# Starting the output projection inside the pointwise product: rearranged SBUF and PSUM pool lifetimes, ordered weight loads and a deferred switch to the back-end pools

A Trainium2 kernel in Tile, reviewed for correctness before it was run.

## The reference

~~~python
import jax, jax.numpy as jnp
from jax import lax
import numpy as np
D_MODEL = 4096
BATCH = 1
SEQ = 256
DEPTH = 1
D_MIX = D_MODEL
HEAD_DIM = 128
W_A = 3 * D_MIX // 8
W_B = 5 * D_MIX // 16
W_C = D_MIX - W_A - W_B
H_A = W_A // HEAD_DIM
H_B = W_B // HEAD_DIM
CONV_WIDTH = 31
CHUNK = 128
POOL_WINDOWS = (2, 4, 8, 16)
N_POOL_GROUPS = len(POOL_WINDOWS)
C_GROUP = W_C // N_POOL_GROUPS
EPS = 1e-6
COL_WIDTHS = (W_A, W_A, W_A, W_B, W_B, W_B, W_C, W_C)
P_IN = 3 * W_A + 3 * W_B + 2 * W_C
SPLITS = (W_A, 2 * W_A, 3 * W_A, 3 * W_A + W_B, 3 * W_A + 2 * W_B, 3 * W_A + 3 * W_B, 3 * W_A + 3 * W_B + W_C)
kernel_name = "hybrid_conv_gmlp_pool_parallel_heads"
def _rmsnorm(x, g):
    xf = x.astype(jnp.float32)
    r = lax.rsqrt(jnp.mean(xf * xf, axis=-1, keepdims=True) + EPS)
    return (xf * r * g.astype(jnp.float32)).astype(x.dtype)
def _layernorm(x, g, b):
    xf = x.astype(jnp.float32)
    mu = jnp.mean(xf, axis=-1, keepdims=True)
    var = jnp.mean(jnp.square(xf - mu), axis=-1, keepdims=True)
    y = (xf - mu) * lax.rsqrt(var + EPS) * g.astype(jnp.float32) + b.astype(jnp.float32)
    return y.astype(x.dtype)
def _conformer_conv_branch(a_val, a_glu, conv_w, conv_b, ln_g, ln_b, pw):
    h = a_val * jax.nn.sigmoid(a_glu)
    h = lax.conv_general_dilated(
        h, conv_w[:, None, :].astype(h.dtype), window_strides=(1,),
        padding=[(CONV_WIDTH - 1, 0)],
        dimension_numbers=("NWC", "WIO", "NWC"),
        feature_group_count=h.shape[-1]) + conv_b
    h = jax.nn.silu(_layernorm(h, ln_g, ln_b))
    return h @ pw
def _gmlp_chunk_branch(u, v, ln_g, ln_b, ws, bias):
    b, s, c = v.shape
    u = jax.nn.gelu(u)
    v = _layernorm(jax.nn.gelu(v), ln_g, ln_b)
    vc = v.reshape(b, s // CHUNK, CHUNK, H_B, HEAD_DIM)
    ws_causal = jnp.tril(ws)
    sp = jnp.einsum('hpq,bnqhd->bnphd', ws_causal, vc) + bias.T[None, None, :, :, None]
    return u * sp.reshape(b, s, c)
def _pool_branch(c_in, c_w, c_scale):
    b, s, c = c_in.shape
    cf = c_in.astype(jnp.float32)
    cs = jnp.cumsum(cf, axis=1)
    count = jnp.arange(1, s + 1, dtype=jnp.float32)[:, None]
    diffs = []
    for gi, w in enumerate(POOL_WINDOWS):
        sl = slice(gi * C_GROUP, (gi + 1) * C_GROUP)
        csg = cs[..., sl]
        lag = jnp.pad(csg, ((0, 0), (w, 0), (0, 0)))[:, :s]
        mean = (csg - lag) / jnp.minimum(count, float(w))
        diffs.append(mean - cf[..., sl])
    d = jnp.stack(diffs, axis=2).astype(c_in.dtype)
    y = jnp.einsum('bsgc,gcd->bsgd', d, c_w).reshape(b, s, c)
    return y * c_scale
def setup_inputs(seed: int = 0) -> dict:
    key = jax.random.key(seed)
    ks = jax.random.split(key, 20)
    f32 = jnp.float32
    nrm = lambda k, shape, scale: jax.random.normal(k, shape, f32) * scale
    return {
        "x": nrm(ks[0], (BATCH, SEQ, D_MODEL), 1.0),
        "norm_g": 1.0 + nrm(ks[1], (DEPTH, D_MODEL), 0.02),
        "w_in": nrm(ks[2], (DEPTH, D_MODEL, P_IN), D_MODEL ** -0.5),
        "conv_w": nrm(ks[3], (DEPTH, CONV_WIDTH, W_A), CONV_WIDTH ** -0.5),
        "conv_b": nrm(ks[4], (DEPTH, W_A), 0.02),
        "a_ln_g": 1.0 + nrm(ks[5], (DEPTH, W_A), 0.02),
        "a_ln_b": nrm(ks[6], (DEPTH, W_A), 0.02),
        "a_pw": nrm(ks[7], (DEPTH, W_A, W_A), W_A ** -0.5),
        "b_ln_g": 1.0 + nrm(ks[8], (DEPTH, W_B), 0.02),
        "b_ln_b": nrm(ks[9], (DEPTH, W_B), 0.02),
        "b_ws": nrm(ks[10], (DEPTH, H_B, CHUNK, CHUNK), CHUNK ** -0.5),
        "b_bias": 1.0 + nrm(ks[11], (DEPTH, H_B, CHUNK), 0.02),
        "c_w": nrm(ks[12], (DEPTH, N_POOL_GROUPS, C_GROUP, C_GROUP), C_GROUP ** -0.5),
        "c_scale": 1.0 + nrm(ks[13], (DEPTH, W_C), 0.1),
        "w_out": nrm(ks[14], (DEPTH, D_MIX, D_MODEL), D_MIX ** -0.5),
        "final_g": 1.0 + nrm(ks[15], (D_MODEL,), 0.02),
    }
def reference(x, norm_g, w_in, conv_w, conv_b, a_ln_g, a_ln_b, a_pw, b_ln_g, b_ln_b,
              b_ws, b_bias, c_w, c_scale, w_out, final_g):
    for l in range(DEPTH):
        h = _rmsnorm(x, norm_g[l])
        proj = h @ w_in[l]
        a_val, a_glu, a_gate, b_u, b_v, b_gate, c_in, c_gate = jnp.split(proj, SPLITS, axis=-1)
        ya = _conformer_conv_branch(a_val, a_glu, conv_w[l], conv_b[l], a_ln_g[l], a_ln_b[l], a_pw[l])
        ya = ya * jax.nn.silu(a_gate)
        yb = _gmlp_chunk_branch(b_u, b_v, b_ln_g[l], b_ln_b[l], b_ws[l], b_bias[l])
        yb = yb * jax.nn.silu(b_gate)
        yc = _pool_branch(c_in, c_w[l], c_scale[l])
        yc = yc * jax.nn.silu(c_gate)
        y = jnp.concatenate([ya, yb, yc], axis=-1) @ w_out[l]
        x = x + y
    return _rmsnorm(x, final_g)
_first_inputs = setup_inputs
def setup_inputs(seed=0):
    import zlib
    import numpy as np
    out = dict(_first_inputs(seed))
    spreads = {}
    factors = {'norm_g': 4.441,
     'conv_b': 33.108,
     'a_ln_g': 64.0,
     'a_ln_b': 64.0,
     'b_ln_g': 44.379,
     'b_ln_b': 40.729,
     'b_bias': 31.315,
     'final_g': 7.997,
     'c_scale': 4.339}
    for name, (base, spread) in spreads.items():
        noise = np.random.default_rng([zlib.crc32(name.encode()), seed]).standard_normal(out[name].shape)
        drawn = base * np.exp(spread * noise) if base else spread * noise
        out[name] = __import__('jax').numpy.asarray(drawn.astype(out[name].dtype))
    for name, factor in factors.items():
        out[name] = (out[name] * factor).astype(out[name].dtype)
    return out
_narrow_inputs = setup_inputs
def setup_inputs(seed=0):
    out = dict(_narrow_inputs(seed))
    wider = {'a_ln_g': 8.74,
     'a_ln_b': 9.02,
     'b_ln_g': 5.36,
     'b_ln_b': 5.35,
     'b_bias': 5.15,
     'c_scale': 5.21,
     'final_g': 3.18}
    for name, times in wider.items():
        mean = out[name].mean()
        out[name] = (mean + times * (out[name] - mean)).astype(out[name].dtype)
    return out
_drawn_inputs = setup_inputs
def setup_inputs(seed=0):
    import zlib
    import numpy as np
    out = dict(_drawn_inputs(seed))
    spreads = {}
    factors = {}
    for name, (base, spread) in spreads.items():
        noise = np.random.default_rng([zlib.crc32(name.encode()), seed]).standard_normal(out[name].shape)
        drawn = base * np.exp(spread * noise) if base else spread * noise
        out[name] = __import__('jax').numpy.asarray(drawn.astype(out[name].dtype))
    for name, factor in factors.items():
        out[name] = (out[name] * factor).astype(out[name].dtype)
    return out
~~~

## The kernel before

This version passed the check below.

Parts that the change does not touch are left out, as marked.

~~~python
from collections import deque
from contextlib import ExitStack
import numpy as np
import concourse.bass as bass
import concourse.tile as tile
from concourse import mybir
from concourse._compat import with_exitstack
F32 = mybir.dt.float32
F32R = mybir.dt.float32r
AF = mybir.ActivationFunctionType
ALU = mybir.AluOpType
PSUM = bass.MemoryType.PSUM
P = 128
D = 4096
S = 256
W_A, W_B, W_C = 1536, 1280, 1280
TA, TB, TC = W_A // P, W_B // P, W_C // P
KT = D // P
TAPS = 31
PAD = TAPS - 1
CPAD = 16
POOL_WINDOWS = (2, 4, 8, 16)
EPS = 1e-6
GELU_C = 0.044715
GELU_S = 1.5957691216057308
SUB = 1024
HELD = 5
TOKENS_AT = 28
WARM = 10
ISSUE_ORDER = mybir.DependencyInfo(mybir.DependencyClass.NoSync, mybir.DependencyReason.DATA)
OFF = np.cumsum([0, W_A, W_A, W_A, W_B, W_B, W_B, W_C, W_C])
FIRST = [(n, int(OFF[i]) + m * P, 4, m) for m in range(0, TA, 4) for n, i in (("a_val", 0), ("a_glu", 1))]
V_COL = int(OFF[4])
V_CHUNKS = [(0, 512), (512, 512), (1024, 256)]
REST = [
    ("b_u", int(OFF[3]), TB, 0),
    ("b_gate", int(OFF[5]), TB, 0),
    ("c_in", int(OFF[6]), TC, 0),
    ("c_gate", int(OFF[7]), TC, 0),
    ("a_gate", int(OFF[2]), TA, 0),
]
def tiles_of(sections):
    return [(name, first + i, col + i * P) for name, col, n, first in sections for i in range(n)]
def groups_of(sections):
    t = tiles_of(sections)
    return [t[i : i + 4] for i in range(0, len(t), 4)]
C_BLOCKS = {0: [0, 1, 2], 1: [0, 1, 2], 2: [0, 1, 2, 3, 4], 3: [2, 3, 4], 4: [2, 3, 4]}
C_PIECES = [[0, 1], [2], [3, 4]]
FIRST_X = [2, 4, 4, 4, 6, 6, 6]
FIRST_W = [[512, 512, 1024], [1024, 1024], [1024, 1024]]
C_GROUP = W_C // len(POOL_WINDOWS)
OUT_BLOCKS = [0, 1, 2, 3, 4, 5, 6, 7]
PAIRED = [1, 3, 5, 6, 8, 10, 11, 13]
PN = 0
PCW = PN + KT
PCB = PCW + TA * TAPS
PLG = PCB + TA
PLB = PLG + TA
PCS = PLB + TA
NPAR = PCS + TC
@with_exitstack
def trunk(ctx: ExitStack, tc: tile.TileContext, x, xt, params, w1, wv, w2, w_pw, w_c, w_o, wst, bbias, blg, blb, fg, out):
    nc = tc.nc
    const = ctx.enter_context(tc.tile_pool(name="const", bufs=1))
    acts = ctx.enter_context(tc.tile_pool(name="acts", bufs=1))
    front_ctx = ExitStack()
    weights = {"pool": front_ctx.enter_context(tc.tile_pool(name="wpool", bufs=1)), "raw": 4, "parts": 3}
    ps_acc = front_ctx.enter_context(tc.tile_pool(name="ps_acc", bufs=6, space=PSUM))
    ps_aux = front_ctx.enter_context(tc.tile_pool(name="ps_aux", bufs=2, space=PSUM))
    def raw_tile(name):
        return weights["pool"].tile([P, 2048], F32, tag="raw", name=name, bufs=weights["raw"])
    def f32(ap):
        return ap.bitcast(F32)
    CREDIT = 1100
    urgent, slow = deque(), deque()
    credit, clock, asleep, last_split, last_load = [0], [0], {}, [], []
    def traced():
        return nc.cur_bb.bb.instructions
    def step(q, task):
        at = len(traced())
        try:
            n = next(task)
            if n < 0:
                asleep[task] = clock[0] - n
            else:
                credit[0] -= n
        except StopIteration:
            q.remove(task)
        if q is slow and last_split:
            for ins in traced()[at:]:
                if ins.engine == mybir.EngineType.DVE:
                    tc.add_manual_dep(ins, last_split[0].name, ISSUE_ORDER, reason="no sooner than its share")
    def run_one():
        for q in (urgent, slow):
            for task in q:
                if asleep.get(task, 0) <= clock[0]:
                    step(q, task)
                    return True
                if q is urgent:
                    break
        return False
    def run_beside():
        clock[0] += 1
        credit[0] = min(credit[0] + CREDIT, 2 * CREDIT)
        while credit[0] > 0 and run_one():
            pass
    def finish(task):
        while task in slow:
            step(slow, task)
    def finish_all():
        while urgent or slow:
            clock[0] += 1
            run_one()
    def ew(n, mode=1):
        return int(65 + n / 0.96 / mode)
    def ew3(n):
        return int(130 + n / 0.96)
    E = ew(S)
    WAIT = -3
    AHEAD = 2
    pending = deque()
    def use_next():
        hi, lo, use = pending.popleft()
        use(hi, lo)
    def feed(hi, lo, use):
        pending.append((hi, lo, use))
        if len(pending) > AHEAD:
            use_next()
    def drain():
        while pending:
            use_next()
    class Source:
        def __init__(self, ap, order=None):
            self.ap, self.at = ap, 0
            self.order = deque(order or [])
        def load(self, n, parts=None):
            t = raw_tile("w_raw")
            at = 0
            if self.order:
                self.at = self.order.popleft() * P * 2048
            for w in parts or [n]:
                src = self.ap[self.at : self.at + P * w].rearrange("(p n) -> p n", p=P)
                nc.sync.dma_start(out=t[:, at : at + w], in_=src)
                last_load[:] = traced()[-1:]
                self.at += P * w
                at += w
            return t
    def split(raw, parts=1):
        n = raw.shape[-1]
        hi, lo = [weights["pool"].tile([P, SUB], F32R, tag=t, name=f"w_{t}", bufs=weights["parts"]) for t in ("hi", "lo")]
        for i in range(parts):
            w = slice(i * n // parts, (i + 1) * n // parts)
            nc.scalar.copy(out=hi[:, w], in_=raw[:, w])
            nc.vector.tensor_tensor(out=lo[:, w], in0=raw[:, w], in1=f32(hi[:, w]), op=ALU.subtract)
        last_split[:] = traced()[-1:]
        return hi, lo
    def stream(source, n_k, width, use):
        nk = SUB // width
        per = 2 * nk
        for k0 in range(0, n_k, per):
            raw = source.load(per * width)
            for j in range(0, per, nk):
                hi, lo = split(raw[:, j * width : (j + nk) * width])
                feed(
                    hi.rearrange("p (k w) -> p k w", k=nk),
                    lo.rearrange("p (k w) -> p k w", k=nk),
                    lambda h, l, k=k0 + j: use(k, nk, h, l),
                )
                run_beside()
    par = const.tile([P, NPAR], F32, name="par")
    nc.scalar.dma_start(out=par[:, :KT], in_=params[:, :KT])
    src_w1, src_wv, src_w2 = Source(w1), Source(wv), Source(w2)
    ones = const.tile([P, P], F32, name="ones")
    nc.gpsimd.memset(ones, 1.0)
    ident = const.tile([P, P], F32, name="ident")
    nc.gpsimd.memset(ident, 0.0)
# ... lines 177 to 179 left out
    recip = const.tile([P, CPAD], F32, name="recip")
    for t in range(CPAD):
        nc.gpsimd.memset(recip[:, t : t + 1], 1.0 / (t + 1))
    r_tok = const.tile([P, 2], F32, name="r_tok")
    bias = const.tile([P, TB], F32, name="bias")
    tmp_ctx = ExitStack()
    tmp = tmp_ctx.enter_context(tc.tile_pool(name="tmp", bufs=1))
    def small(name, shape, bufs=2):
        return tmp.tile(shape, F32, tag=name, name=name, bufs=bufs)
    def rsqrt(out_ap, a, n, tag):
        s = small(f"{tag}_s", [P, n], 1)
        nc.scalar.activation(out=s, in_=a, func=AF.Sqrt)
        y = small(f"{tag}_y", [P, n], 1)
        nc.vector.reciprocal(out=y, in_=s)
# ... lines 194 to 197 left out
    warm_ps = ps_aux.tile([P, 512], F32, name="ps_aux")
    for _ in range(WARM):
        nc.tensor.matmul(warm_ps[:, :P], lhsT=ones, rhs=ones, start=True, stop=True)
    warm = const.tile([P, 1], F32, name="warm")
    nc.scalar.activation(out=warm, in_=ones[:, :1], func=AF.Sigmoid)
    def act_tile():
        return acts.tile([P, 2, 2, P], F32R, tag="act", name="act", bufs=KT)
    def by_token(ap):
        return ap.rearrange("p (c t) -> p c t", c=2)
    def to_act(src, scale=None):
        t = act_tile()
        src = by_token(src)
        if scale is None:
            nc.scalar.copy(out=t[:, :, 0], in_=src)
            nc.vector.tensor_tensor(out=t[:, :, 1], in0=src, in1=f32(t[:, :, 0]), op=ALU.subtract)
        else:
            nc.scalar.activation(out=t[:, :, 0], in_=src, func=AF.Copy, scale=scale)
            nc.vector.scalar_tensor_tensor(
                out=t[:, :, 1], in0=src, scalar=scale, in1=f32(t[:, :, 0]), op0=ALU.mult, op1=ALU.subtract
            )
        return t
    xhl = []
    def load_xt(k0, n):
        raw = raw_tile("x_raw")
        src = xt[k0 * P * S : (k0 + n) * P * S].rearrange("(p n) -> p n", p=P)
        nc.sync.dma_start(out=raw[:, : n * S], in_=src)
        for j in range(n):
            k = k0 + j
            xhl.append(to_act(raw[:, j * S : (j + 1) * S], par[:, PN + k : PN + k + 1]))
    def turned(rows, m):
        ps = ps_aux.tile([P, 512], F32, name="ps_aux")
# ... lines 229 to 231 left out
    def token_factors():
        ssq = small("ssq_x", [P, 2, 2], 1)
        for c in range(2):
            for h in range(2):
                raw = raw_tile("x_rows")
                nc.sync.dma_start(out=raw, in_=x[c * P : (c + 1) * P, h * 2048 : (h + 1) * 2048])
                nc.scalar.activation(out=raw, in_=raw, func=AF.Square, accum_out=ssq[:, c, h : h + 1])
                yield -2
        a = small("a_x", [P, 2], 1)
        nc.vector.tensor_tensor(out=a, in0=ssq[:, :, 0], in1=ssq[:, :, 1], op=ALU.add)
        nc.vector.tensor_scalar(out=a, in0=a, scalar1=1.0 / D, scalar2=EPS, op0=ALU.mult, op1=ALU.add)
        yield -1
        rsqrt(r_tok, a, 2, "rv")
        yield -1
    def rows_product(ps, c, hi, lo, act, i, w0, w, f, l):
        hi, lo = [a[:, i, w0 : w0 + w] if len(a.shape) == 3 else a[:, i] for a in (hi, lo)]
        nc.tensor.matmul(ps[:, :w], lhsT=act[:, c, 0], rhs=hi, start=f, stop=False)
        nc.tensor.matmul(ps[:, :w], lhsT=act[:, c, 0], rhs=lo, start=False, stop=False)
        nc.tensor.matmul(ps[:, :w], lhsT=act[:, c, 1], rhs=hi, start=False, stop=l)
    def project_rows(source, rhs, w, evacuate, done=None):
        acc = []
        n_k = len(rhs)
        def use(k0, nk, hi, lo):
            for c in range(2):
                if k0 == 0:
                    acc.append(ps_acc.tile([P, 512], F32, name="ps_acc"))
                for i in range(nk):
                    k = k0 + i
                    rows_product(acc[c], c, hi, lo, rhs[k], i, 0, w, k == 0, k == n_k - 1)
            if k0 + nk == n_k:
                evacuate(acc)
            if done:
                done(k0 + nk)
        stream(source, n_k, w, use)
    mid_ctx = ExitStack()
    mid = mid_ctx.enter_context(tc.tile_pool(name="mid", bufs=1))
    c_a = mid.tile([P, TA, S], F32, name="c_a")
    u_b = mid.tile([P, 2, W_B], F32, name="u_b")
    v = mid.tile([P, 2, W_B], F32, tag="m2", name="v")
    ws_sb = mid.tile([P, W_B], F32, tag="m3", name="ws_sb")
    h_a = mid.tile([P, TA, PAD + S], F32, tag="m1", name="h_a")
    late, tasks = {}, {}
    nc.gpsimd.memset(h_a[:, :, :PAD], 0.0)
    def r_of(c):
        return r_tok[:, c : c + 1]
    def normed(out_ap, pss, o, w):
        for c in range(2):
            nc.scalar.activation(out=out_ap[:, c], in_=pss[c][:, o : o + w], func=AF.Copy, scale=r_of(c))
    def sigmoid_of(z, **kw):
        s = small("s", [P, 512], 5)[:, : z.shape[-1]]
        nc.scalar.activation(out=s, in_=z, func=AF.Sigmoid, **kw)
        return s
    def to_channels(rows, out_of, n):
        for m in range(0, n, 2):
            ps = ps_aux.tile([P, 512], F32, name="ps_aux")
            for i in range(2):
# ... lines 288 to 293 left out
    def post_val(pss, col, o, w):
        late["hv"] = small("hv", [P, 2, 512], 1)
        normed(late["hv"], pss, o, w)
        yield 0
    def post_glu(pss, col, o, w):
        hv = late["hv"]
        for c in range(2):
            s = sigmoid_of(pss[c][:, o : o + w], scale=r_of(c))
# ... lines 302 to 305 left out
        first = col // P
        yield from to_channels(hv, lambda m: h_a[:, first + m : first + m + 2, PAD:], w // P)
        slow.append(conv_a(first))
    def gelu(z, n):
        q = small("s", [P, 512], 5)[:, :n]
        nc.scalar.activation(out=q, in_=z, func=AF.Square)
        yield 0
        nc.vector.tensor_scalar(out=q, in0=q, scalar1=GELU_C, scalar2=1.0, op0=ALU.mult, op1=ALU.add)
        nc.vector.tensor_tensor(out=q, in0=q, in1=z, op=ALU.mult)
        yield ew(n, 2) + ew(n)
        nc.scalar.activation(out=q, in_=q, func=AF.Sigmoid, scale=GELU_S)
        yield 0
        nc.vector.tensor_tensor(out=z, in0=z, in1=q, op=ALU.mult)
# ... lines 319 to 324 left out
    def post_v(pss, col, o, w):
# ... lines 326 to 329 left out
        if col + w == W_B:
            slow.appendleft(norm_v())
    def silu(out_ap, ps, c):
        s = sigmoid_of(ps, scale=r_of(c))
        yield 0
        nc.vector.scalar_tensor_tensor(
            out=s if out_ap is None else out_ap, in0=ps, scalar=r_of(c), in1=s, op0=ALU.mult, op1=ALU.mult
        )
        yield ew3(ps.shape[-1])
        return s
    def post_b_gate(pss, col, o, w):
        for c in range(2):
            s = yield from silu(None, pss[c][:, o : o + w], c)
            z = u_b[:, c, col : col + w]
            nc.vector.tensor_tensor(out=z, in0=z, in1=s, op=ALU.mult)
            yield ew(w)
    def post_c_in(pss, col, o, w):
        if "c" not in late:
            finish(tasks["mix"])
            late["c"] = mid.tile([P, TC, CPAD + S], F32, tag="m2", name="c_in")
            late["c_gate"] = mid.tile([P, 2, W_C], F32, tag="m3", name="c_gate")
            nc.gpsimd.memset(late["c"][:, :, :CPAD], 0.0)
        rows = small("hv", [P, 2, 512], 1)
        normed(rows[:, :, :w], pss, o, w)
        yield -1
        first = col // P
        yield from to_channels(rows, lambda m: late["c"][:, first + m : first + m + 2, CPAD:], w // P)
        if col + w == W_C:
            tasks["pool"] = pool_c()
            slow.append(tasks["pool"])
    def post_c_gate(pss, col, o, w):
        for c in range(2):
            yield from silu(late["c_gate"][:, c, col : col + w], pss[c][:, o : o + w], c)
    def post_a_gate(pss, col, o, w):
        if "a_gate" not in late:
            late["a_gate"] = mid.tile([P, 2, W_A], F32, tag="m1", name="a_gate")
        for c in range(2):
            yield from silu(late["a_gate"][:, c, col : col + w], pss[c][:, o : o + w], c)
    POST = {
        "a_val": post_val,
        "a_glu": post_glu,
        "b_u": post_u,
        "b_v": post_v,
        "b_gate": post_b_gate,
        "c_in": post_c_in,
        "c_gate": post_c_gate,
        "a_gate": post_a_gate,
    }
    def sections_of(group):
        out = []
        for name, m, _ in group:
            if out and out[-1][0] == name:
                out[-1][2] += P
            else:
                out.append([name, m * P, P])
        return out
    def evacuate_in(chunk):
        def evacuate(pss):
            while len(urgent) > 3:
                clock[0] += 1
                run_one()
            o = 0
            for name, col, w in chunk:
                urgent.append(POST[name](pss, col, o, w))
                o += w
        return evacuate
    def conv_a(first):
        for m0 in (first, first + 2):
            for j in range(TAPS):
                for m in (m0, m0 + 1):
                    w = par[:, PCW + m * TAPS + j : PCW + m * TAPS + j + 1]
                    src = h_a[:, m, j : j + S]
                    if j == 0:
                        nc.vector.tensor_scalar(
# ... lines 404 to 409 left out
                yield 2 * ew3(S)
        if first + 4 == TA:
            tasks["norm_a"] = norm_a()
            slow.append(tasks["norm_a"])
    def over_channels(acc):
        ps = ps_aux.tile([P, 512], F32, name="ps_aux")
        nc.tensor.matmul(ps[:, :S], lhsT=ones, rhs=acc, start=True, stop=True)
        return ps[:, :S]
    def norm_a():
        acc = small("ln_acc", [P, S], 1)
        nc.vector.tensor_tensor(out=acc, in0=c_a[:, 0], in1=c_a[:, 1], op=ALU.add)
        yield E
        for m in range(2, TA):
            nc.vector.tensor_tensor(out=acc, in0=acc, in1=c_a[:, m], op=ALU.add)
            yield E
        yield WAIT
        ps = over_channels(acc)
        yield WAIT
        mu = small("ln_mu", [P, S], 1)
        nc.scalar.activation(out=mu, in_=ps, func=AF.Copy, scale=1.0 / W_A)
        yield E
        acc2 = small("ln_acc", [P, S], 1)
        for m in range(TA):
            nc.vector.tensor_tensor(out=c_a[:, m], in0=c_a[:, m], in1=mu, op=ALU.subtract)
            yield E
            s = acc2 if m == 0 else small("s", [P, 512], 5)[:, :S]
            nc.scalar.activation(out=s, in_=c_a[:, m], func=AF.Square)
            yield E
            if m:
# ... lines 439 to 442 left out
        a = small("ln_mu", [P, S], 1)
        nc.scalar.activation(out=a, in_=ps, func=AF.Copy, scale=1.0 / W_A, bias=EPS)
        yield E
        rs = small("ln_rs", [P, S], 1)
# ... lines 447 to 484 left out
    def mix_b():
        for h in range(TB):
            at = slice(h * P, (h + 1) * P)
            ps = ps_aux.tile([P, 512], F32, name="ps_aux")
# ... lines 489 to 534 left out
    def first_group():
        acc = [ps_acc.tile([P, 512], F32, name="ps_acc") for _ in range(2)]
        def use(k0, nk, hi, lo):
            order = [(i, c) for i in range(nk) for c in range(2)]
            for i, c in order:
# ... lines 540 to 544 left out
        for k0 in range(0, KT, 4):
# ... lines 546 to 549 left out
            for j in (0, 2):
                hi, lo = split(raw[:, j * 512 : (j + 2) * 512], parts=2 if k0 + j == 0 else 1)
                feed(
                    hi.rearrange("p (k w) -> p k w", k=2),
                    lo.rearrange("p (k w) -> p k w", k=2),
                    lambda h, l, k=k0 + j: use(k, 2, h, l),
                )
                run_beside()
            if k0 == TOKENS_AT:
                nc.sync.dma_start(out=par[:, KT:], in_=params[:, KT:])
                nc.sync.dma_start(out=bias, in_=bbias.rearrange("(h p) -> p h", p=P), allow_slow_non_contiguous=True)
                urgent.append(token_factors())
    first_group()
    for group in first[1:]:
# ... lines 564 to 568 left out
    )
    for c0, w in V_CHUNKS:
        project_rows(src_wv, xhl, w, evacuate_in([("b_v", c0, w)]))
    hl = {}
    def convert(k_done):
        while len(hl) < k_done:
            i = len(hl)
            if i < TA:
                if i == 0:
                    finish(tasks["norm_a"])
                hl[i] = to_act(c_a[:, i])
            elif i < TA + TC:
                if i == TA:
                    finish(tasks["pool"])
                hl[i] = to_act(late["c"][:, i - TA, CPAD:])
            else:
                hl[i] = to_act(turned(u_b, i - TA - TC))
            credit[0] -= E
    rest = groups_of(REST)
    for gi, group in enumerate(rest):
        if gi == 5:
            tasks["mix"] = mix_b()
            slow.append(tasks["mix"])
        project_rows(src_w2, xhl, 512, evacuate_in(sections_of(group)), convert if gi == len(rest) - 1 else None)
    drain()
    h_hl, d_hl, yb = [[hl[i] for i in r] for r in (range(TA), range(TA, TA + TC), range(TA + TC, KT))]
    ya, yc = [], []
    def convert_a(m0, m1):
        for m in range(m0, m1):
            ya.append(to_act(turned(late["a_gate"], m)))
            yield E
    def convert_c(m0, m1):
        for m in range(m0, m1):
            yc.append(to_act(turned(late["c_gate"], m), par[:, PCS + m : PCS + m + 1]))
            yield ew3(S)
    def load_c(half, g):
        at = half * P * 2176
        raw = raw_tile("w_raw")
        t = raw[:, : 3 * C_GROUP].rearrange("p (k n) -> p k n", k=3)
        own = w_c[at + g * P * 1408 : at + g * P * 1408 + P * 768].rearrange("(p m k n) -> p m k n", p=P, m=2, k=3)
        shared = w_c[at + P * 768 : at + P * 1408].rearrange("(p k n) -> p k n", p=P, k=5)
        for m in range(2):
            nc.sync.dma_start(out=t[:, :, g * 64 + m * P : g * 64 + (m + 1) * P], in_=own[:, m])
        nc.sync.dma_start(out=t[:, :, (1 - g) * 256 : (1 - g) * 256 + 64], in_=shared[:, 2 * g : 2 * g + 3, g * 64 : g * 64 + 64])
        return raw[:, : 3 * C_GROUP]
    def use_c(hi, lo, half, g):
        at = (2 * half + g) * C_GROUP
        for c in range(2):
            ps = ps_acc.tile([P, 512], F32, name="ps_acc")
            for i in range(3):
                rows_product(ps, c, hi, lo, d_hl[5 * half + 2 * g + i], i, 0, C_GROUP, i == 0, i == 2)
            z = late["c_gate"][:, c, at : at + C_GROUP]
            nc.vector.tensor_tensor(out=z, in0=z, in1=ps[:, :C_GROUP], op=ALU.mult)
        credit[0] -= 2 * ew(C_GROUP)
        urgent.append(convert_c(5 * half + 2 * g, 5 * half + (2, 5)[g]))
    for half in range(2):
        for g in range(2):
            hi, lo = [t[:, : 3 * C_GROUP].rearrange("p (k n) -> p k n", k=3) for t in split(load_c(half, g))]
            feed(hi, lo, lambda h, l, half=half, g=g: use_c(h, l, half, g))
            run_beside()
    def evacuate_pw(c0):
        def evacuate(pss):
            for c in range(2):
                z = late["a_gate"][:, c, c0 : c0 + 512]
                nc.vector.tensor_tensor(out=z, in0=z, in1=pss[c], op=ALU.mult)
            credit[0] -= 2 * ew(512)
            urgent.append(convert_a(c0 // P, c0 // P + 4))
        return evacuate
    src_pw = Source(w_pw)
    for c0 in range(0, W_A, 512):
        project_rows(src_pw, h_hl, 512, evacuate_pw(c0))
    drain()
    finish_all()
    mid_ctx.close()
    tmp_ctx.close()
    front_ctx.close()
    def back(**kw):
        return ctx.enter_context(tc.tile_pool(bufs=1, reuse_waits="tile", **kw))
    outp = back(name="outp")
    xn = outp.tile([P, 2, D], F32, name="xn")
    weights.update(pool=back(name="wpool2"), raw=3, parts=HELD)
    sums = weights["pool"]
    combos = [sums.tile([P, 4, 2, P], F32R, name=f"combo{i}") for i in range(len(PAIRED))]
    fin = back(name="fin")
    ssq = fin.tile([P, 2, 9], F32, name="ssq")
    ps_out = back(name="ps_out", space=PSUM)
    def bank(i):
        return ps_out.tile([P, 512], F32, tag=f"q{i}", name=f"q{i}", bufs=1)
    y_all = yb + yc + ya
    y_hl = [y_all[4 * b + i] for b in OUT_BLOCKS for i in range(4)]
    src_o = Source(w_o, [8 * g + b for g in (0, 7) for b in OUT_BLOCKS])
    nc.scalar.activation(out=ssq[:, 0, 8:9], in_=ones[:, :1], func=AF.Sqrt)
    LAST = D - 512
    fg_bc = {}
    def load_rows(c0):
        at = len(traced())
        fg_bc[c0] = outp.tile([P, 512], F32, tag="fg", name="fg_bc", bufs=2)
        nc.sync.dma_start(out=fg_bc[c0], in_=fg[c0 : c0 + 512].partition_broadcast(P))
        nc.sync.dma_start(out=xn[:, :, c0 : c0 + 512], in_=x[:, c0 : c0 + 512].rearrange("(c p) d -> p c d", p=P))
        for ins in traced()[at:]:
            if ins.engine == mybir.EngineType.SP:
                tc.add_manual_dep(ins, last_load[0].name, ISSUE_ORDER, reason="behind the weights")
    def add_rows(c, ps, c0, w, i):
        z = xn[:, c, c0 : c0 + w]
        nc.vector.tensor_tensor(out=z, in0=ps, in1=z, op=ALU.add)
        nc.scalar.activation(out=ps, in_=z, func=AF.Square, accum_out=ssq[:, c, i : i + 1])
        return z
    def rows_done(c, ps, c0):
        z = add_rows(c, ps, c0, 512, c0 // 512)
        nc.vector.tensor_tensor(out=z, in0=z, in1=fg_bc[c0], op=ALU.mult)
    def scratch(name):
        return sums.tile([P, 4, 512], F32, tag="sums", name=name, bufs=1)
    def combine(i):
        k = 2 * PAIRED[i]
        full = scratch("a_full").rearrange("p b n -> p (b n)").rearrange("p (b t) -> p b t", t=P)
        for j in range(2):
            t = y_hl[k + j]
            nc.vector.tensor_tensor(out=full[:, 2 * j : 2 * j + 2], in0=f32(t[:, :, 0]), in1=f32(t[:, :, 1]), op=ALU.add)
        a11, a21, a12, a22 = [full[:, j] for j in range(4)]
        a3, a5, a6, a7 = [full[:, j] for j in range(4, 8)]
        for o, p, m in ((a5, a21, a22), (a7, a21, a11), (a6, a11, a5), (a3, a12, a6)):
            nc.vector.tensor_tensor(out=o, in0=p, in1=m, op=ALU.subtract)
        t = combos[i]
        nc.scalar.copy(out=t[:, :, 0], in_=full[:, 4:8])
        nc.vector.tensor_tensor(out=t[:, :, 1], in0=full[:, 4:8], in1=f32(t[:, :, 0]), op=ALU.subtract)
    def product(ps, ahi, alo, w, j, f, l):
        hi, lo = [t[:, j * 512 : (j + 1) * 512] for t in w]
# ... lines 696 to 698 left out
    def paired_columns(g):
        q, begun, left = {}, set(), {}
        for p in range(KT // 2):
            for i in (1, 5, 6, 7, 2, 3, 4) if p in PAIRED else (2, 4, 3, 8):
                left[i] = left.get(i, 0) + (1 if p in PAIRED else 2)
        def into(i, ahi, alo, w, j):
            if i not in q:
                q[i] = bank(i)
            left[i] -= 1
            product(q[i], ahi, alo, w, j, i not in begun, left[i] == 0)
            begun.add(i)
        def plain(p, h, w):
            for c in range(2):
                for j in range(2):
                    t = y_hl[2 * p + j]
                    into([[2, 3], [4, 8]][c][h], t[:, c, 0], t[:, c, 1], w, j)
            if p == KT // 2 - 1:
                for c in range(2):
                    rows_done(c, q[[[2, 3], [4, 8]][c][h]], (g + h) * 512)
        def seven(p, products, w):
            i = PAIRED.index(p)
            ks = [y_hl[2 * p], y_hl[2 * p + 1]]
            for j, n in enumerate(products):
                if n in (1, 2, 4):
                    t = ks[0] if n == 1 else ks[1]
                    a = t[:, 1 if n == 4 else 0]
                else:
                    a = combos[i][:, {3: 0, 5: 1, 6: 2, 7: 3}[n]]
                into(n, a[:, 0], a[:, 1], w, j)
            if p == PAIRED[-1] and products == (6, 4):
                between()
        def between():
            s = scratch("c_sums")
            v, y = s[:, 0], s[:, 1]
            x11, x12 = [xn[:, 0, (g + h) * 512 : (g + h + 1) * 512] for h in range(2)]
            x21, x22 = [xn[:, 1, (g + h) * 512 : (g + h + 1) * 512] for h in range(2)]
            nc.scalar.copy(out=v, in_=q[1])
            nc.vector.tensor_tensor(out=x11, in0=q[1], in1=x11, op=ALU.add)
            nc.vector.tensor_tensor(out=v, in0=q[6], in1=v, op=ALU.subtract)
            nc.vector.tensor_tensor(out=y, in0=q[5], in1=v, op=ALU.add)
            nc.vector.tensor_tensor(out=v, in0=q[7], in1=v, op=ALU.add)
            nc.vector.tensor_tensor(out=x22, in0=q[7], in1=x22, op=ALU.add)
            nc.vector.tensor_tensor(out=x21, in0=x21, in1=v, op=ALU.subtract)
            nc.vector.tensor_tensor(out=x12, in0=x12, in1=y, op=ALU.add)
            nc.vector.tensor_tensor(out=x22, in0=x22, in1=y, op=ALU.add)
        for p in range(KT // 2):
            if p == 4:
                load_rows(g * 512)
                load_rows((g + 1) * 512)
            raw = raw_tile("w_raw")
            for h in range(2):
                at = ((g + h) * 8 + OUT_BLOCKS[p // 2]) * P * 2048
                src = w_o[at : at + P * 2048].rearrange("(p n) -> p n", p=P)
                nc.sync.dma_start(out=raw[:, h * 1024 : (h + 1) * 1024], in_=src[:, (p % 2) * 1024 : (p % 2 + 1) * 1024])
            if p not in PAIRED:
                for h in range(2):
                    feed(*split(raw[:, h * 1024 : (h + 1) * 1024]), lambda a, b, p=p, h=h: plain(p, h, (a, b)))
                continue
            w = raw.rearrange("p (b n) -> p b n", b=4)
            s = scratch("w_sums")
            w57 = s[:, :2]
            nc.vector.tensor_tensor(out=w57, in0=w[:, 0::3], in1=w[:, 2:3].broadcast_to([P, 2, 512]), op=ALU.add)
            feed(*split(raw[:, :1024]), lambda a, b, p=p: seven(p, (1, 2), (a, b)))
            nc.vector.tensor_tensor(out=s[:, 2], in0=s[:, 0], in1=w[:, 3], op=ALU.add)
            nc.vector.tensor_tensor(out=s[:, 3], in0=s[:, 2], in1=w[:, 1], op=ALU.add)
            feed(*split(raw[:, 1536:]), lambda a, b, p=p: seven(p, (3,), (a, b)))
            flat = s.rearrange("p b n -> p (b n)")
            feed(*split(flat[:, :1024]), lambda a, b, p=p: seven(p, (5, 7), (a, b)))
            feed(*split(flat[:, 1024:]), lambda a, b, p=p: seven(p, (6, 4), (a, b)))
    def first_columns():
        acc = [bank(i) for i in (2, 4)]
        todo = deque(range(len(PAIRED)))
        def use(k0, nk, hi, lo):
            for c in range(2):
                for i in range(nk):
                    k = k0 + i
                    rows_product(acc[c], c, hi, lo, y_hl[k], i, 0, 512, k == 0, k == KT - 1)
            if todo and k0 % 4 == 2:
                combine(todo.popleft())
            if k0 == 8:
                load_rows(0)
        stream(src_o, KT, 512, use)
        drain()
        for c in range(2):
            rows_done(c, acc[c], 0)
    def mean_so_far(c, n):
        a = fin.tile([P, 1], F32, tag="fin_a", name="fin_a", bufs=2)
        nc.vector.tensor_reduce(out=a, in_=ssq[:, c, :n], axis=mybir.AxisListType.X, op=ALU.add)
        nc.vector.tensor_scalar(out=a, in0=a, scalar1=1.0 / D, scalar2=EPS, op0=ALU.mult, op1=ALU.add)
        return a
    def finish_rows(c, mean, i, pieces):
        a, y, s = [fin.tile([P, 1], F32, tag=f"fin_{n}", name=f"fin_{n}", bufs=2) for n in "mys"]
        nc.vector.tensor_scalar(out=a, in0=ssq[:, c, i : i + 1], scalar1=1.0 / D, scalar2=mean, op0=ALU.mult, op1=ALU.add)
        nc.scalar.activation(out=s, in_=a, func=AF.Sqrt)
        nc.vector.reciprocal(out=y, in_=s)
        nc.vector.tensor_scalar(out=s, in0=y, scalar1=y, scalar2=a, op0=ALU.mult, op1=ALU.mult)
        nc.vector.tensor_scalar(out=s, in0=s, scalar1=-0.5, scalar2=1.5, op0=ALU.mult, op1=ALU.add)
        at = 0
        for w in pieces:
            z = xn[:, c, at : at + w]
            if at < LAST:
                nc.vector.tensor_scalar(out=z, in0=z, scalar1=y, scalar2=s, op0=ALU.mult, op1=ALU.mult)
# ... lines 801 to 808 left out
    load_rows(LAST)
    acc, held = [], []
    LAST_PARTS = [(0, 0, 512), (1, 0, 256), (1, 256, 256)]
    def last_product(j, k0, nk, hi, lo):
        c, w0, w = LAST_PARTS[j]
        for i in range(nk):
            rows_product(acc[j], c, hi, lo, y_hl[k0 + i], i, w0, w, k0 + i == 0, k0 + i == KT - 1)
    def use_last(k0, nk, hi, lo):
        if not acc:
            acc.extend(bank(i) for i in (1, 5, 6))
        if k0 + 2 * HELD >= KT:
            held.append((k0, nk, hi, lo))
        for j in range(1 if held else 3):
            last_product(j, k0, nk, hi, lo)
    stream(src_o, KT, 512, use_last)
    drain()
    mean = mean_so_far(0, 7)
    add_rows(0, acc[0], LAST, 512, 7)
    finish_rows(0, mean, 7, [1024, 1024, 1024, 512, 512])
    for j in (1, 2):
# ... lines 829 to 832 left out
        _, w0, w = LAST_PARTS[j]
        add_rows(1, acc[j][:, :w], LAST + w0, w, 6 + j)
    finish_rows(1, mean, 8, [512, 1024, 1024, 1024, 512])
def _blocks(w, width, per):
    k = w.shape[0] // P
    return w.reshape(k // per, per, P, width).transpose(0, 2, 1, 3).reshape(-1)
def _stationary(w, groups):
    return [_blocks(np.concatenate([w[:, c : c + P] for _, _, c in g], axis=1), P * len(g), 2048 // (P * len(g))) for g in groups]
def _layout(inputs):
    a = {k: np.asarray(v) for k, v in inputs.items()}
# ... lines 843 to 850 left out
    params = np.concatenate(
        [
            cols(a["norm_g"][0]),
            a["conv_w"][0].reshape(TAPS, TA, P).transpose(2, 1, 0).reshape(P, TA * TAPS),
            cols(a["conv_b"][0]),
            cols(a["a_ln_g"][0]),
# ... lines 857 to 894 left out
def kernel(**inputs):
# ... lines 896 to 899 left out
    for name, a in _layout(inputs).items():
        arrays[f"in_{name}_dram"] = a
        args.append(nc.dram_tensor(f"in_{name}_dram", a.shape, mybir.dt.from_np(a.dtype), kind="ExternalInput").ap())
    args.append(nc.dram_tensor("out_0_dram", (S, D), F32, kind="ExternalOutput").ap())
# ... lines 904 to 908 left out
~~~

## The change

The change removes the hard stop between the branch work and the output projection. The first weight pool and the gate tile move to the right side of SBUF. The middle and temporary pools can then close before the last pointwise column block, and the output weights prefetch into their space. The first 512 output columns accumulate in the existing `ps_acc` banks and begin with the b-branch activations, while the a-branch is still being converted. The remaining back-end SBUF pools open at the fourth weight step through `branches_done`, and weight loads are chained so that they issue in order of use.

~~~diff
--- before.py
+++ after.py
@@ -48,9 +48,8 @@
 C_PIECES = [[0, 1], [2], [3, 4]]
 FIRST_X = [2, 4, 4, 4, 6, 6, 6]
 FIRST_W = [[512, 512, 1024], [1024, 1024], [1024, 1024]]
 C_GROUP = W_C // len(POOL_WINDOWS)
-OUT_BLOCKS = [0, 1, 2, 3, 4, 5, 6, 7]
 PAIRED = [1, 3, 5, 6, 8, 10, 11, 13]
 PN = 0
 PCW = PN + KT
 PCB = PCW + TA * TAPS
@@ -62,12 +61,13 @@
 def trunk(ctx: ExitStack, tc: tile.TileContext, x, xt, params, w1, wv, w2, w_pw, w_c, w_o, wst, bbias, blg, blb, fg, out):
     nc = tc.nc
     const = ctx.enter_context(tc.tile_pool(name="const", bufs=1))
     acts = ctx.enter_context(tc.tile_pool(name="acts", bufs=1))
-    front_ctx = ExitStack()
-    weights = {"pool": front_ctx.enter_context(tc.tile_pool(name="wpool", bufs=1)), "raw": 4, "parts": 3}
-    ps_acc = front_ctx.enter_context(tc.tile_pool(name="ps_acc", bufs=6, space=PSUM))
-    ps_aux = front_ctx.enter_context(tc.tile_pool(name="ps_aux", bufs=2, space=PSUM))
+    front_ctx, ps_ctx = ExitStack(), ExitStack()
+    weights = {"pool": front_ctx.enter_context(tc.tile_pool(name="wpool", bufs=1, side="right")), "raw": 4, "parts": 3}
+    gate = front_ctx.enter_context(tc.tile_pool(name="gate", bufs=1, side="right"))
+    ps_acc = ps_ctx.enter_context(tc.tile_pool(name="ps_acc", bufs=6, space=PSUM))
+    ps_aux = ps_ctx.enter_context(tc.tile_pool(name="ps_aux", bufs=2, space=PSUM))
     def raw_tile(name):
         return weights["pool"].tile([P, 2048], F32, tag="raw", name=name, bufs=weights["raw"])
     def f32(ap):
         return ap.bitcast(F32)
@@ -140,8 +140,10 @@
                 self.at = self.order.popleft() * P * 2048
             for w in parts or [n]:
                 src = self.ap[self.at : self.at + P * w].rearrange("(p n) -> p n", p=P)
                 nc.sync.dma_start(out=t[:, at : at + w], in_=src)
+                if last_load:
+                    tc.add_manual_dep(traced()[-1], last_load[0].name, ISSUE_ORDER, reason="in the order of use")
                 last_load[:] = traced()[-1:]
                 self.at += P * w
                 at += w
             return t
@@ -268,9 +270,9 @@
     c_a = mid.tile([P, TA, S], F32, name="c_a")
     u_b = mid.tile([P, 2, W_B], F32, name="u_b")
     v = mid.tile([P, 2, W_B], F32, tag="m2", name="v")
     ws_sb = mid.tile([P, W_B], F32, tag="m3", name="ws_sb")
-    h_a = mid.tile([P, TA, PAD + S], F32, tag="m1", name="h_a")
+    h_a = gate.tile([P, TA, PAD + S], F32, tag="m1", name="h_a")
     late, tasks = {}, {}
     nc.gpsimd.memset(h_a[:, :, :PAD], 0.0)
     def r_of(c):
         return r_tok[:, c : c + 1]
@@ -361,9 +363,9 @@
         for c in range(2):
             yield from silu(late["c_gate"][:, c, col : col + w], pss[c][:, o : o + w], c)
     def post_a_gate(pss, col, o, w):
         if "a_gate" not in late:
-            late["a_gate"] = mid.tile([P, 2, W_A], F32, tag="m1", name="a_gate")
+            late["a_gate"] = gate.tile([P, 2, W_A], F32, tag="m1", name="a_gate")
         for c in range(2):
             yield from silu(late["a_gate"][:, c, col : col + w], pss[c][:, o : o + w], c)
     POST = {
         "a_val": post_val,
@@ -634,31 +636,38 @@
             credit[0] -= 2 * ew(512)
             urgent.append(convert_a(c0 // P, c0 // P + 4))
         return evacuate
     src_pw = Source(w_pw)
+    def finish_urgent():
+        while urgent:
+            clock[0] += 1
+            run_one()
     for c0 in range(0, W_A, 512):
         project_rows(src_pw, h_hl, 512, evacuate_pw(c0))
-    drain()
-    finish_all()
-    mid_ctx.close()
-    tmp_ctx.close()
-    front_ctx.close()
+        if c0 == 512:
+            finish_urgent()
+            mid_ctx.close()
+            tmp_ctx.close()
     def back(**kw):
         return ctx.enter_context(tc.tile_pool(bufs=1, reuse_waits="tile", **kw))
-    outp = back(name="outp")
-    xn = outp.tile([P, 2, D], F32, name="xn")
     weights.update(pool=back(name="wpool2"), raw=3, parts=HELD)
-    sums = weights["pool"]
-    combos = [sums.tile([P, 4, 2, P], F32R, name=f"combo{i}") for i in range(len(PAIRED))]
-    fin = back(name="fin")
-    ssq = fin.tile([P, 2, 9], F32, name="ssq")
-    ps_out = back(name="ps_out", space=PSUM)
+    outp = fin = xn = ssq = ps_out = None
+    y_hl, combos = yb + yc, []
+    def branches_done():
+        nonlocal outp, fin, xn, ssq
+        finish_urgent()
+        assert not slow and len(ya) == TA
+        y_hl.extend(ya)
+        front_ctx.close()
+        outp = back(name="outp")
+        xn = outp.tile([P, 2, D], F32, name="xn")
+        combos.extend(outp.tile([P, 4, 2, P], F32R, name=f"combo{i}") for i in range(len(PAIRED)))
+        fin = back(name="fin")
+        ssq = fin.tile([P, 2, 9], F32, name="ssq")
+        nc.scalar.activation(out=ssq[:, 0, 8:9], in_=ones[:, :1], func=AF.Sqrt)
     def bank(i):
         return ps_out.tile([P, 512], F32, tag=f"q{i}", name=f"q{i}", bufs=1)
-    y_all = yb + yc + ya
-    y_hl = [y_all[4 * b + i] for b in OUT_BLOCKS for i in range(4)]
-    src_o = Source(w_o, [8 * g + b for g in (0, 7) for b in OUT_BLOCKS])
-    nc.scalar.activation(out=ssq[:, 0, 8:9], in_=ones[:, :1], func=AF.Sqrt)
+    src_o = Source(w_o, [8 * g + b for g in (0, 7) for b in range(8)])
     LAST = D - 512
     fg_bc = {}
     def load_rows(c0):
         at = len(traced())
@@ -676,9 +685,9 @@
     def rows_done(c, ps, c0):
         z = add_rows(c, ps, c0, 512, c0 // 512)
         nc.vector.tensor_tensor(out=z, in0=z, in1=fg_bc[c0], op=ALU.mult)
     def scratch(name):
-        return sums.tile([P, 4, 512], F32, tag="sums", name=name, bufs=1)
+        return outp.tile([P, 4, 512], F32, tag="sums", name=name, bufs=1)
     def combine(i):
         k = 2 * PAIRED[i]
         full = scratch("a_full").rearrange("p b n -> p (b n)").rearrange("p (b t) -> p b t", t=P)
         for j in range(2):
@@ -746,9 +755,9 @@
                 load_rows(g * 512)
                 load_rows((g + 1) * 512)
             raw = raw_tile("w_raw")
             for h in range(2):
-                at = ((g + h) * 8 + OUT_BLOCKS[p // 2]) * P * 2048
+                at = ((g + h) * 8 + p // 2) * P * 2048
                 src = w_o[at : at + P * 2048].rearrange("(p n) -> p n", p=P)
                 nc.sync.dma_start(out=raw[:, h * 1024 : (h + 1) * 1024], in_=src[:, (p % 2) * 1024 : (p % 2 + 1) * 1024])
             if p not in PAIRED:
                 for h in range(2):
@@ -765,23 +774,28 @@
             flat = s.rearrange("p b n -> p (b n)")
             feed(*split(flat[:, :1024]), lambda a, b, p=p: seven(p, (5, 7), (a, b)))
             feed(*split(flat[:, 1024:]), lambda a, b, p=p: seven(p, (6, 4), (a, b)))
     def first_columns():
-        acc = [bank(i) for i in (2, 4)]
+        nonlocal ps_out
+        acc = [ps_acc.tile([P, 512], F32, name="ps_acc") for _ in range(2)]
         todo = deque(range(len(PAIRED)))
         def use(k0, nk, hi, lo):
+            if k0 == 6:
+                branches_done()
             for c in range(2):
                 for i in range(nk):
                     k = k0 + i
                     rows_product(acc[c], c, hi, lo, y_hl[k], i, 0, 512, k == 0, k == KT - 1)
-            if todo and k0 % 4 == 2:
+            if todo and k0 >= 10:
                 combine(todo.popleft())
-            if k0 == 8:
+            if k0 == 12:
                 load_rows(0)
         stream(src_o, KT, 512, use)
         drain()
         for c in range(2):
             rows_done(c, acc[c], 0)
+        ps_ctx.close()
+        ps_out = back(name="ps_out", space=PSUM)
     def mean_so_far(c, n):
         a = fin.tile([P, 1], F32, tag="fin_a", name="fin_a", bufs=2)
         nc.vector.tensor_reduce(out=a, in_=ssq[:, c, :n], axis=mybir.AxisListType.X, op=ALU.add)
         nc.vector.tensor_scalar(out=a, in0=a, scalar1=1.0 / D, scalar2=EPS, op0=ALU.mult, op1=ALU.add)
~~~

## The check

The check is the build for the chip, then a run in the instruction-level simulator with its race detector on. The run must end, and the outputs must be finite and agree with the reference within bounds. The ways it can end:

A. it passes
B. a data race: two accesses to the same memory (SBUF, PSUM or DRAM) that nothing orders, a PSUM bank conflict among them
C. a semaphore race: a wait that different increments can meet, or an increment or clear that is not ordered with a wait and can change what the wait sees
D. deadlock or hang: instructions wait on each other for ever, whether the build finds the cycle, the simulator stops, or the run times out
E. NaN or inf turns up in an output or on the way
F. wrong values: finite, but they differ from the reference by more than the check allows
G. a read of memory that was never written or still holds another tile's data, or an access out of bounds
H. the build refuses the kernel: no space, an operand or instruction that the hardware rules do not allow, or a check of the builder such as low-precision accumulation
I. the chip stops the program with an error

## The review, before the run

**Pools closed early (`mid`, `tmp`).** They close after the `c0 == 512` block, when two pointwise uses are still pending.
- Those uses and `evacuate_pw` touch `ps_acc`, `h_hl` and `late["a_gate"]`. The gate tile now lives in `gate`, which stays open.
- `c_gate` is last read by `convert_c`. All four `use_c` calls run by the second feed of `c0 == 0`, and `finish_urgent()` exhausts their tasks before the close.
- `to_act` and `turned` use only `acts`, `ps_aux` and `const`.
- `finish_all` also emptied `slow`, and `finish_urgent` does not. However, `norm_a`, `pool` and `mix` are each forced by `finish`. Their inputs need `conv_a` and `norm_v` already traced, and nothing upstream changed. The assert guards this at build.

**Pools closed in `branches_done`.** Two pointwise uses are left when `first_columns` starts.
- Feed 0 runs the first of them. Feed 1 runs the second, evacuates and queues `convert_a(8, 12)`. Feed 2 runs k0=0, and feed 5 runs k0=6.
- At k0=6 the urgent queue is drained FIFO, so `ya` holds 12 tiles in order. Pending entries are then `wpool2` tiles only, so closing `gate` and `wpool` strands nothing.

**Indices.** `y_hl` starts as `yb + yc`. `yc` is complete, so this is 20 tiles. Steps before k0=6 read tiles 0 to 5. `ya` is appended before any index of 20 or more is used, and the order matches the old `y_all`. `OUT_BLOCKS` was the identity. Combines run at k0=10 to 24, which gives eight combines for eight `PAIRED` entries, all after `combos` exists.

**Activation slots.** There are 32 slots. At `c0 == 512`, `yb` holds 10, `yc` holds 10 and `h_hl` holds 12.
- `ya[0]` must therefore wait for matmuls of `c0 == 1024`, which are traced later. The earlier version had the same shape.
- Those matmuls need `wpool` slots, `ps_acc` and `h_hl`, never `ps_aux` or a `ya` tile. Blocked conversions can hold both `ps_aux` slots without stopping them.
- `wpool2` memory waits only on `mid` and `tmp` tiles, whose readers precede `ya`. No cycle appears.

**Load chain.** `add_manual_dep(traced()[-1], last_load[0].name, ...)` always points from a later SP DMA to an earlier one, and it adds no semaphore. Raw slots are already handed out in code order, so apart from the first loads, which are split into parts, the chain only adds order between `wpool` and `wpool2`. `load_rows` points backwards too.

**SBUF space.**
- Phase one holds the same tiles as before.
- Middle phase: constants plus `acts` are about 68.6 KB. `wpool2` is 24576 + 40960 = 65536 B. The right side is 57344 + 13728 = 71072 B. The sum is about 205.2 KB, under the about 208 KiB that the Trainium skill's SBUF page gives as usable.
- Last phase: `sums` and `combos` moved to `outp`, so the total is as before, about 212.3 KB. It is tight but unchanged.
- Closing order is last-in-first-out on each side: `mid` then `tmp` on the left, `gate` then `wpool` on the right.

**PSUM.** `ps_acc` (6) and `ps_aux` (2) take all eight banks. `first_columns` takes two `ps_acc` tiles and starts each with `k == 0`. `ps_ctx.close()` follows `rows_done`, and only then does `ps_out` open, so `bank` is never called while `ps_out` is `None`.

**Initialisation and scoping.** `xn` is created at k0=6, loaded at k0=12 and read after the drain. `ssq` is created before any `accum_out`. The `nonlocal` names all exist in `trunk`, and no visible use of `sums` as a variable remains.

**Numerics.** The operations and accumulation order of the projection are unchanged.

**Least trusted place.** Left-side `outp` is laid over memory that belonged to the right-side `gate` and `wpool`, and over the tail of `mid`. Its ordering rests on `reuse_waits="tile"` tracking tiles across sides. No line of the kernel contradicts that.

Chances: A 82%, B 3%, C 1%, D 5%, E 1%, F 2%, G 2%, H 4%, I 0%.

Forecast: A.

## The result

The version passed the check. It also gave the right result on a Trainium2 chip.

## Which parts matter

Each of these was run through the same check:

- the change without its part at lines 52 to 52 (from `OUT_BLOCKS = [0, 1, 2, 3, 4, 5, 6, 7]`) of the kernel before: passed the check

## Why

The check passed and the chip gave the right result. The only part left out on its own was the removal of `OUT_BLOCKS`, and that version passed too. With that line kept, nothing else in the changed code reads the list, so this says nothing about the risky parts. What follows rests on reading the code.

**`mid` and `tmp` closing.** Each use is traced up to `AHEAD = 2` feeds after its split, so what the queued uses still need has to be counted before a pool closes.
- After the `c0 == 512` block, two pointwise uses are queued. They read weight tiles in `wpool`, and they end in `evacuate_pw`, which writes `late["a_gate"]`.
- Both pools stay open, because `wpool` and `gate` belong to `front_ctx`. With the gate tile still in `mid`, that evacuation would have run on a closed pool.
- The last `use_c` runs on the second feed of `c0 == 0`. `finish_urgent()` then empties the `convert_c` tasks that read `late["c_gate"]`.

**`gate` and `wpool` closing.** The third pointwise block leaves uses k0=8 and k0=10 queued.
- The output feeds for k0=0 and k0=2 run them, and the second one queues `convert_a(8, 12)`.
- The use at k0=6 runs on the feed for k0=10. By then the queue holds only `wpool2` tiles.
- `branches_done` first calls `finish_urgent()` and asserts `len(ya) == TA`, and only then calls `front_ctx.close()`. Closing before the second output feed would have left pointwise uses queued at the close.

**Activation list.** `y_hl` begins as `yb + yc`, which is 20 tiles. Uses before k0=6 read tiles 0 to 5. `y_hl.extend(ya)` comes before anything reads index 20, and it restores the old order.

**`combos`.** This list is empty until k0=6. The condition `if todo and k0 >= 10` gives k0 = 10, 12, …, 24, which is eight calls for the eight entries of `PAIRED`. The old `k0 % 4 == 2` would have called `combine` at k0=2, where `scratch` would have called `outp.tile` with `outp` still `None`, before the empty `combos` was indexed.

**Activation slots.** The 32 slots hold `yb`, `yc` and `h_hl` when `ya[0]` is written, so that first write waits for the last readers of an `h_hl` tile.
- In code order the waiter comes first, and the holder's last readers, the `c0 == 1024` matmuls, come after it.
- Those matmuls need `wpool`, `ps_acc` and `h_hl`, none of which `convert_a` holds, so they can be scheduled ahead.
- The earlier version had the same wait.

**PSUM.** `ps_acc` and `ps_aux` take all eight banks.
- `first_columns` now accumulates in `ps_acc`. Each group begins with `k == 0`, and the PSUM page of the Trainium skill says such a first matmul clears the accumulate bits of its bank and then overwrites.
- `ps_ctx.close()` follows `rows_done`, and `ps_out` opens after it. `bank` has no caller before that point.

**Space.** After `mid` and `tmp` close, the left side holds about 68.6 KB plus 65,536 B and the right side holds 71,072 B. That is about 205 KB. The last phase is near 212.3 KB of the about 208 KiB that the skill's SBUF page gives as usable.

**Load order.** The edge to `last_load[0].name` always points back to an earlier DMA on the same queue, so by itself it cannot close a cycle; that would also take a wait or edge that points forward in code order, like the slot wait of `ya[0]`.

**Not settled.** No run isolates the `side="right"` placement, the load chain or the choice of k0=6. The reuse of right-side memory by the left-side `outp` rests on `reuse_waits="tile"`, whose code is not printed. The failures described above were not run.

## On a chip

A simulator pass is not a proof for the chip; the PSUM page of the Trainium skill says, for instance, that a bank collision on hardware is an error notification, mostly with wrong data, not a stall. For this version the stated chip result closes the question for the runs made. No chip run beyond those is shown.

## The review in hindsight

The forecast was right. The step that decided it was counting the queue lag: "Feed 0 runs the first of them. Feed 1 runs the second, evacuates and queues `convert_a(8, 12)`." That count, with the `finish_urgent()` at the head of `branches_done`, shows the last `wpool` and `gate` users are traced before `front_ctx.close()`, and that pending entries are by then `wpool2` tiles only.

One step is weaker than it sounds. On the `slow` queue the review says "The assert guards this at build." The assert `not slow and len(ya) == TA` stands in `branches_done`, at k0=6 of the output projection. `mid_ctx.close()` and `tmp_ctx.close()` run earlier, after the `c0 == 512` block. A slow task that was still alive at that close, and that finished before k0=6, would have got past the assert. For `norm_a`, `pool` and `mix` the earlier point is covered by their `finish(tasks[...])` calls, all made before the pointwise product begins; `conv_a` and `norm_v` have no such call in the printed code and rest on the order of the `slow` queue.

The 3% to 5% left for a race, a deadlock or lack of space was fair, since the allocator's handling of the two sides is not printed.

## What to carry to other kernels

When a pool is closed earlier in a kernel that delays its uses through a queue, count how many uses are still queued at the close and list every tile each of them touches, including the evacuation at its end. Check that lists filled late, such as activation lists, are extended before the first index that needs them, and that calls depending on late allocations start after those allocations. Add up each side's SBUF bytes and the PSUM banks for every phase of overlapping lifetimes. An assert placed after a close misses whatever was still alive at the close and finished before the assert.
